# A change to a kernel

A Trainium2 kernel in raw Bass. Each change is traced through the code before it is run; then its result is given, and at the end why.

## The inputs

From the reference program:

~~~python
D_MODEL = 1024
BATCH = 1
SEQ = 1024
DEPTH = 1
DEC_BATCH = 1
DEC_SEQ = 512
PAST_LEN = 128
D_FF = 2816
N_HEADS_A = 8
N_KV_A = 2
HEAD_DIM_A = 64
GROUP_A = N_HEADS_A // N_KV_A
WINDOW = 128
BLOCK = 128
N_HEADS_B = 8
Q_LORA = 256
KV_LORA = 128
NOPE_B = 64
ROPE_B = 32
QK_DIM_B = NOPE_B + ROPE_B
V_DIM_B = 64
ROPE_THETA = 10000.0
EPS = 1e-6
A_Q = N_HEADS_A * HEAD_DIM_A
A_KV = N_KV_A * HEAD_DIM_A
IN_WIDTH = A_Q + 2 * A_KV + Q_LORA + KV_LORA + ROPE_B
MIX_WIDTH = N_HEADS_A * HEAD_DIM_A + N_HEADS_B * V_DIM_B
N_MOD = 9
kernel_name = "hymba_swa_mla_macaron_adaln_encoder"
_drawn_inputs = setup_inputs
def setup_inputs(seed: int = 0) -> dict:
    key = jax.random.key(seed)
    ks = jax.random.split(key, 32)
    f32 = jnp.float32
    def nrm(k, shape, std):
        return jax.random.normal(k, shape, f32) * std
    def gain(k, dim):
        return 1.0 + 0.02 * jax.random.normal(k, (DEPTH, dim), f32)
    L = DEPTH
    return {
        "x_prompt": nrm(ks[0], (BATCH, SEQ, D_MODEL), 1.0),
        "x_sample": nrm(ks[1], (DEC_BATCH, DEC_SEQ, D_MODEL), 1.0),
        "c_prompt": nrm(ks[2], (BATCH, D_MODEL), 1.0),
        "c_sample": nrm(ks[3], (DEC_BATCH, D_MODEL), 1.0),
        "ada_w": nrm(ks[4], (L, D_MODEL, N_MOD * D_MODEL), D_MODEL ** -0.5),
        "ada_b": nrm(ks[5], (L, N_MOD * D_MODEL), 0.02),
        "ffn1_norm": gain(ks[6], D_MODEL),
        "ffn1_wg": nrm(ks[7], (L, D_MODEL, D_FF), D_MODEL ** -0.5),
        "ffn1_wu": nrm(ks[8], (L, D_MODEL, D_FF), D_MODEL ** -0.5),
        "ffn1_wd": nrm(ks[9], (L, D_FF, D_MODEL), D_FF ** -0.5),
        "mix_norm": gain(ks[10], D_MODEL),
        "w_in": nrm(ks[11], (L, D_MODEL, IN_WIDTH), D_MODEL ** -0.5),
        "swa_q_norm": gain(ks[12], HEAD_DIM_A),
        "swa_k_norm": gain(ks[13], HEAD_DIM_A),
        "swa_sink": nrm(ks[14], (L, N_HEADS_A), 0.5),
        "mla_q_lora_norm": gain(ks[15], Q_LORA),
        "mla_w_uq": nrm(ks[16], (L, Q_LORA, N_HEADS_B * QK_DIM_B), Q_LORA ** -0.5),
        "mla_kv_lora_norm": gain(ks[17], KV_LORA),
        "mla_w_ukv": nrm(ks[18], (L, KV_LORA, N_HEADS_B * (NOPE_B + V_DIM_B)), KV_LORA ** -0.5),
        "mla_q_norm": gain(ks[19], QK_DIM_B),
        "mla_k_norm": gain(ks[20], QK_DIM_B),
        "w_out": nrm(ks[21], (L, MIX_WIDTH, D_MODEL), MIX_WIDTH ** -0.5),
        "ffn2_norm": gain(ks[22], D_MODEL),
        "ffn2_wg": nrm(ks[23], (L, D_MODEL, D_FF), D_MODEL ** -0.5),
        "ffn2_wu": nrm(ks[24], (L, D_MODEL, D_FF), D_MODEL ** -0.5),
        "ffn2_wd": nrm(ks[25], (L, D_FF, D_MODEL), D_FF ** -0.5),
        "final_norm": gain(ks[26], D_MODEL),
    }
def setup_inputs(seed=0):
    import zlib
    import numpy as np
    out = dict(_drawn_inputs(seed))
    spreads = {}
    factors = {'ffn1_norm': 6.682,
     'mix_norm': 8.0,
     'swa_q_norm': 8.0,
     'swa_k_norm': 8.0,
     'swa_sink': 8.0,
     'mla_q_lora_norm': 8.0,
     'mla_kv_lora_norm': 8.0,
     'mla_q_norm': 8.0,
     'mla_k_norm': 8.0,
     'ffn2_norm': 7.522,
     'final_norm': 2.823}
    for name, (base, spread) in spreads.items():
        noise = np.random.default_rng([zlib.crc32(name.encode()), seed]).standard_normal(out[name].shape)
        drawn = base * np.exp(spread * noise) if base else spread * noise
        out[name] = __import__('jax').numpy.asarray(drawn.astype(out[name].dtype))
    for name, factor in factors.items():
        out[name] = (out[name] * factor).astype(out[name].dtype)
    return out
~~~

## The kernel

This version passes the check below. Parts that the changes do not touch are left out, as marked.

~~~python
from contextlib import ExitStack
import concourse.bass as bass
import numpy as np
from concourse import mybir
F32 = mybir.dt.float32
F32R = mybir.dt.float32r
BF16 = mybir.dt.bfloat16
ALU = mybir.AluOpType
ACT = mybir.ActivationFunctionType
AX_X = mybir.AxisListType.X
P = 128
D = 1024
# ... lines 13 to 16 left out
NCH = TOK // CH
# ... lines 18 to 49 left out
def build(nc, io):
    with ExitStack() as ctx:
# ... lines 52 to 152 left out
        z_sb, z_sq, sw_hl, qb_sb, kb_sb = placed(HW + 37888, [
            ("z_sb", [P, W_IN], F32), ("z_sq", [P, 5 * P], F32), ("sw_hl", [P, 2, 5 * P], F32R),
            ("qb_sb", [P, HB, QKB], F32), ("kb_sb", [P, HB, QKB], F32)])
# ... lines 156 to 168 left out
        x_sqm, = placed(HW + 37888, [("x_sqm", [P, 2, 2, TOK], F32)])
# ... lines 170 to 215 left out
        sq_used = sem("sq_used")
        sq_paired = sem("sq_paired")
        root_ready = sem("root_ready")
# ... lines 219 to 279 left out
        ones_set = sem("ones_set")
        va_written, sw_written, vb_written = sem("va_written"), sem("sw_written"), sem("vb_written")
# ... lines 282 to 303 left out
        def first_round(f, it):
            return f == 0 and isinstance(it, int) and it == 0
        def gu_order(f, it):
            if first_round(f, it):
                return [(n, c) for c in range(NCH) for n in range(2)] + [(n, c) for n in (2, 3) for c in range(NCH)]
            if f == 1 and isinstance(it, int) and it == 0:
# ... lines 310 to 329 left out
        def last_round(it):
            return isinstance(it, int) and it == NPAIR - 1
# ... lines 332 to 340 left out
        def ffn_loads(sp, f):
# ... lines 342 to 344 left out
            def body(it, ada):
                for n in range(UNITS):
# ... lines 347 to 354 left out
                    if n == 1 and f == 0 and isinstance(it, int) and it == 0:
# ... lines 356 to 387 left out
        def ffn_split_lo(pool, f):
            base = f * PER_FFN
            def body(it, ada):
                for n in range(UNITS):
                    pool.wait_ge(w_hi_ready, it * UNITS + (base + n + 1))
                    pool.tensor_tensor(W_lo[:, n % WS, :], raw[:, n % RS, :], W_hi[:, n % WS, :].bitcast(F32),
                                       ALU.subtract).then_inc(w_ready, 1)
            ffn_rounds(pool, f, body)
        def three_pass(pe, out, w_hi, w_lo, m_hi, m_lo, first, last):
            pe.matmul(out, w_hi, m_hi, start=first, stop=False)
            pe.matmul(out, w_hi, m_lo, start=False, stop=False)
            return pe.matmul(out, w_lo, m_hi, start=False, stop=last)
        def ada_reduce(pe, it):
            pe.wait_ge(acc_done, it * (NCH * KD) + DS)
            pe.wait_ge(ada_chain, ada_unit(it, ADA_PER - 1) * ADA_N + 3 * ADA_N)
            for j in range(P // QB):
                mm = pe.matmul(PS[j * QB:(j + 1) * QB, 6, 0:2 * ADA_PER], fold[:, :],
                               ada_part[:, :, :, j].rearrange("p r s -> p (r s)"), start=True, stop=True)
            mm.then_inc(ada_red, 1)
        def first_pairs(pe):
            for n in range(2):
                pe.wait_ge(w_ready, n + 1 + RS)
            for c in range(NCH):
                col = slice(c * CH, (c + 1) * CH)
                pe.wait_ge(silu_done, c + 1)
                pe.wait_ge(hid_ready, c + 1)
                if c == 1:
                    pe.wait_ge(ada_kept, 6)
                for k in range(KD):
                    pe.wait_ge(h_ready, (c + 1) * KD + k + 1)
                    w = slice(k * P, (k + 1) * P)
                    for n in range(2):
                        mm = three_pass(pe, PS[:, 3 * n + c, :], W_hi[:, n, w], W_lo[:, n, w],
                                        H_hi[:, k, col], H_lo[:, k, col], k == 0, k == KD - 1)
                        if k == KD - 1:
                            mm.then_inc(ffn_steps, 1)
            ada_turn(pe, 4)
            ada_turn(pe, 5)
        def ffn_pe(pe, f):
            def body(it, ada):
                if first_round(f, it):
                    first_pairs(pe)
                for n, c in gu_order(f, it):
                    if first_round(f, it) and n < 2:
                        continue
                    t, role = n // 2, n % 2
                    pe.wait_ge(w_ready, it * UNITS + (f * PER_FFN + n + 1 + RS))
                    if n == 0:
                        pe.wait_ge(h_ready, (f * NCH + c + 2) * KD)
                    pe.wait_ge((silu_done, hid_ready)[role], it * 6 + (f * FT * NCH + t * NCH + c + 1))
                    for k in range(KD):
                        col = slice(c * CH, (c + 1) * CH)
                        w = slice(k * P, (k + 1) * P)
                        mm = three_pass(pe, PS[:, 3 * role + c, :], W_hi[:, n % WS, w], W_lo[:, n % WS, w],
                                        H_hi[:, k, col], H_lo[:, k, col], k == 0, k == KD - 1)
                    mm.then_inc(ffn_steps, 1)
                    if ada and n * NCH + c == ADA_AT:
                        ada_reduce(pe, it)
                    if f == 1 and isinstance(it, int) and it == 0 and (n, c) == (0, 0):
                        sums_pe(pe, 2, NCH - 1, 1)
                for t in range(2):
                    pe.wait_ge(w_ready, it * UNITS + (f * PER_FFN + 5 + t + RS))
                if ada:
                    pe.wait_ge(ada_mod_kept, it)
                for c in range(NCH):
                    pe.wait_ge(hid_ready, it * 6 + (f * FT * NCH + NCH + c + 1 + 3))
                    for m in range(KD):
                        i = c * KD + m
                        pe.wait_ge(acc_done, it * (NCH * KD) + (f * NPAIR * NCH * KD + i + 1))
                        for t in range(2):
                            w = slice(m * P, (m + 1) * P)
                            col = slice(c * CH, (c + 1) * CH)
                            mm = three_pass(pe, PS[:, 6 + i % DS, :], W_hi[:, 1 + t, w], W_lo[:, 1 + t, w],
                                            hid_hi[:, t, col], hid_lo[:, t, col], t == 0, t == 1)
                        mm.then_inc(ffn_steps, 1)
                        if f == 0 and last_round(it) and c > 0 and m in (3, 6):
# ... lines 464 to 471 stand in the diff
            ffn_rounds(pe, f, body)
        def hid_silu(act, f, it, t, c):
            act.wait_ge(ffn_steps, gu_step(f, it, 2 * t, c))
            act.activation(hid_g[:, t, c * CH:(c + 1) * CH], PS[:, c, :], ACT.Silu).then_inc(silu_done, 1)
        def hid_high(act, f, it, t, c):
            i = t * NCH + c
            act.wait_ge(prod_done, it * 6 + (f * FT * NCH + i + 1 + 3))
            if i == 0:
                act.wait_ge(ffn_steps, pair_start(f, it))
            act.activation(hid_hi[:, t, c * CH:(c + 1) * CH], PS[:, 3 + c, :], ACT.Copy).then_inc(hid_hi_done, 1)
        def ffn_act(act, f):
            def body(it, ada):
                for n in range(4):
                    if n == 3 and not first_round(f, it) or not isinstance(it, int) or it > 0:
                        ffn_split_hi(act, f, it, n)
                for t in range(2):
                    for c in range(NCH + 1):
                        if c < NCH:
                            hid_silu(act, f, it, t, c)
                        if first_round(f, it) and t == 0 and c == 2:
                            ffn_split_hi(act, 0, 0, 3)
                        if c > 0:
                            hid_high(act, f, it, t, c - 1)
                    if t == 0:
                        ffn_split_hi(act, f, it, 4)
                        ffn_split_hi(act, f, it, 5)
                if f == 0 and last_round(it):
                    mix_weight_hi(act, range(4))
                    sums_act(act, 1, 0)
                    mix_weight_hi(act, range(4, N_MW))
                    root_act(act, 1, 0)
                    sums_act(act, 1, 1)
                    act.wait_ge(gate_ready, 2)
                    act_h(act, 0)
# ... lines 506 to 512 stand in the diff
            out = PS[:, 6, 0:2 * ADA_PER].rearrange("p (j s) -> p j s", s=2)
            for c in range(NCH):
                mm = dve.tensor_tensor(mod[:, bass.ds(it * ADA_PER + (ADA_FIRST - ADA_PER), ADA_PER), c],
                                       out[:, :, int(c * CH >= S_PROMPT)],
                                       par[:, bass.ds(it * ADA_PER + (ADA_FIRST - ADA_PER), ADA_PER)], ALU.add)
            mm.then_inc(ada_mod_kept, 1)
        def ffn_dve(dve, f):
            g = 2 * f
            def body(it, ada):
                for t in range(2):
                    for r in range(3 * t, 3 * t + 3) if ada else ():
                        ada_sum(dve, it, r)
                    for c in range(NCH):
                        i = t * NCH + c
                        dve.wait_ge(silu_done, it * 6 + (f * FT * NCH + i + 1 + 3))
                        dve.wait_ge(ffn_steps, gu_step(f, it, 2 * t + 1, c))
                        col = slice(c * CH, (c + 1) * CH)
                        dve.tensor_tensor(PS[:, 3 + c, :], hid_g[:, t, col], PS[:, 3 + c, :], ALU.mult).then_inc(prod_done, 1)
                        dve.wait_ge(hid_hi_done, it * 6 + (f * FT * NCH + i + 1))
                        dve.tensor_tensor(hid_lo[:, t, col], PS[:, 3 + c, :], hid_hi[:, t, col].bitcast(F32),
                                          ALU.subtract).then_inc(hid_ready, 1)
                        if ada and i == NCH + 1:
                            ada_mods(dve, it)
                        if first_round(f, it) and i == NCH - 1:
                            first_gates(dve)
                if f == 0 and last_round(it):
                    later_mods(dve)
                for i in range(NCH * KD):
                    c, m = i // KD, i % KD
                    dve.wait_ge(ffn_steps, down_step(f, it, i))
                    xt = XT[:, m, c * CH:(c + 1) * CH]
                    dve.scalar_tensor_tensor(out=xt, in0=PS[:, 6 + i % DS, :], scalar=hgate[:, g, m, c:c + 1], in1=xt,
                                             op0=ALU.mult, op1=ALU.add).then_inc(acc_done, 1)
                    if f == 1 and last_round(it) and c > 0 and m % 2 == 0 and i > KD:
                        y_scale(dve, (c - 1) * TPC + m // 2 - 1 if m > 0 else (c - 1) * TPC - 1)
                    if f == 0 and last_round(it):
                        if i in (KD + 1, KD + 3):
                            pair_up(dve, 1, 0, (i - KD) // 2)
                        if i in (KD + 7, 2 * KD + 1):
                            root_dve(dve, 1, 0, int(i > 2 * KD))
                        if i in (2 * KD + 2, 2 * KD + 5):
                            pair_up(dve, 1, 1, (i - 2 * KD) // 4)
                if f == 1 and last_round(it):
                    for t in range((NCH - 1) * TPC - 1, NT):
                        y_scale(dve, t)
# ... lines 558 to 564 stand in the diff
            for b in (1, 2):
                for c in range(NCH):
                    sc, g = (SC1, SC2, SC3)[b] * KD, (G1, G2, G3)[b] * KD
                    dve.scalar_tensor_tensor(out=hscale[:, b, :, c], in0=mod[:, sc:sc + KD, c], scalar=1.0,
                                             in1=par[:, ROW_G + b * KD:ROW_G + (b + 1) * KD],
                                             op0=ALU.add, op1=ALU.mult)
                    mm = dve.tensor_scalar(hgate[:, b, :, c], mod[:, g:g + KD, c], (0.5, 1.0, 0.5)[b], None, ALU.mult)
            mm.then_inc(gate_ready, 1)
            dve.wait_ge(gate_ready, 2)
        NPP = KD // 2
        def sq_slot(i, j):
            if i // NCH == 1:
                c = i % NCH
                if c == 0 and j >= 4:
                    return x_sqw[j % 4 // 2][:, j % 2, :]
                if c == 2 and j == 7:
                    return x_sqa[:, :]
                return x_sqm[:, j % 4 // 2, j % 2, j // 4 * CH:(j // 4 + 1) * CH]
            return x_sq[:, j % 4, :]
        def rstd_of(i):
            c = i % NCH
            return rstd_m[:, c * CH:(c + 1) * CH] if i // NCH == 1 else rstd[:, c, :]
        def sums_act(act, b, c, span=(0, KD)):
            i, col = b * NCH + c, slice(c * CH, (c + 1) * CH)
            for j in range(*span):
                k = (j + 4) % KD if b == 0 else j
                if b == 0 and j == 4:
                    act.wait_ge(x_kept_v, 2 + TPC * (c + 1))
                if b == 2:
                    act.wait_ge(wo_added, c * KD + k + 1)
                if b == 1:
                    whole = c == 0 or c == 1 and j >= 4
                    act.wait_ge(acc_done, DS + (NPAIR - 1) * NCH * KD + c * KD + (KD if whole else j + 1))
                    if c > 0:
                        act.wait_ge(sq_used, (i - 1) * NPP + j // 2 + 3)
                else:
                    act.wait_ge(sq_used, i * NPP + j // 2 + 1)
                act.activation(sq_slot(i, j), XT[:, k, col], ACT.Square).then_inc(sq_ready, 1)
        def pair_up(eng, b, c, half=None):
            i = b * NCH + c
            for p in range(NPP) if half is None else range(2 * half, 2 * half + 2):
                eng.wait_ge(sq_ready, i * KD + 2 * p + 2)
                eng.tensor_tensor(sq_slot(i, 2 * p), sq_slot(i, 2 * p), sq_slot(i, 2 * p + 1), ALU.add).then_inc(sq_paired, 1)
        def root_act(act, b, c):
            i = b * NCH + c
            act.wait_ge(sq_used, i * NPP + (NPP + 2))
            act.activation(rstd_of(i), PS[:, (6, 5, 6)[b], :], ACT.Sqrt, bias=eps_col[:, 0:1],
                           scale=1.0 / D).then_inc(root_ready, 1)
        def sums_pe(pe, b, c, half=None):
            i = b * NCH + c
            pe.wait_ge(root_ready, i + 1)
            for p in range(NPP) if half is None else range(2 * half, 2 * half + 2):
                pe.wait_ge(sq_paired, i * NPP + p + 1)
                pe.matmul(PS[:, (6, 5, 6)[b], :], ones[:, :], sq_slot(i, 2 * p), start=(p == 0),
                          stop=(p == NPP - 1)).then_inc(sq_used, 1)
        def root_dve(dve, b, c, half=None):
            i = b * NCH + c
            dve.wait_ge(root_ready, i + 2)
            r = rstd_of(i) if half is None else rstd_of(i)[:, half * (CH // 2):(half + 1) * (CH // 2)]
            mm = dve.reciprocal(r, r)
            if half != 0:
                mm.then_inc(rstd_ready, 1)
        def apply_act(act, f, c, k):
            i, col = c, slice(c * CH, (c + 1) * CH)
            act.wait_ge(xn_ready, (NCH + i) * KD + (k + 1))
            act.activation(H_hi[:, k, col], xn2[:, k % 2, :], ACT.Identity,
                           bias=mod[:, (SH1, SH3)[f] * KD + k, c:c + 1]).then_inc(hi_ready, 1)
        def apply_act_first(act, c):
            col = slice(c * CH, (c + 1) * CH)
            for k in range(KD):
                act.wait_ge(xn_ready, c * KD + k + 1)
                act.activation(H_hi[:, k, col], xn[:, k % 2, :], ACT.Identity,
                               bias=mod[:, SH1 * KD + k, c:c + 1]).then_inc(hi_ready, 1)
        def apply_dve_first(dve, c):
            col = slice(c * CH, (c + 1) * CH)
            dve.wait_ge(rstd_ready, c + 1)
            for k in range(KD + 1):
# ... lines 642 to 738 left out
        def ada_turn(pe, b):
            pe.wait_ge(ada_kept, b + 1)
            if b >= 4:
                pe.wait_ge(root_ready, NCH + 1)
# ... lines 743 to 772 left out
        def x_sums(act, c):
# ... lines 774 to 784 left out
            act.activation(x_stat[:, c * TPC:(c + 1) * TPC, 1], x_stat[:, c * TPC:(c + 1) * TPC, 0], ACT.Sqrt,
                           bias=eps_col[:, 0:1], scale=1.0 / D).then_inc(root_ready, 1)
# ... lines 787 to 809 left out
        def start_act(act):
            act.sem_inc(x_kept_s, 2)
            act.sem_inc(silu_done, 3)
            act.sem_inc(root_ready, 1)
# ... lines 814 to 849 left out
        def spread_dve(dve, c):
            dve.wait_ge(root_ready, c + 2)
# ... lines 852 to 859 left out
            dve.sem_inc(x_kept_v, 2)
            dve.sem_inc(ada_chain, 2 * ADA_N - 1)
            dve.sem_inc(prod_done, 3)
            dve.sem_inc(h_ready, KD)
            dve.sem_inc(hid_ready, 3)
            dve.sem_inc(acc_done, 2)
            dve.memset(ones[:, :], 1.0)
            for i, n in enumerate((1, DA, QKB)):
                dve.memset(eps_col[:, i:i + 1], EPS * n)
            dve.memset(rows[:, :], 1.0).then_inc(consts_set, 1)
            dve.wait_ge(silu_ready, 1)
            dve.tensor_copy(par[:, :], PS[:, 4, 0:NROW]).then_inc(par_ready, 1)
            dve.tensor_tensor(fold4[:, :], ident[0:4, 0:2], ident[0:4, 2:4], ALU.add).then_inc(par_ready, 1)
            dve.wait_ge(silu_ready, 2)
            dve.tensor_tensor(c_hl[:, :, 2:4], silu_c[:, :, :], c_hl[:, :, 0:2].bitcast(F32), ALU.subtract).then_inc(par_ready, 1)
            x_keep_dve(dve, 0)
            spread_dve(dve, 0)
            x_keep_dve(dve, 1)
            spread_dve(dve, 1)
            x_keep_dve(dve, 2)
            spread_dve(dve, 2)
            for b in range(4):
                for p in range(KD // 2):
                    ada_split_lo(dve, b, p)
            dve.wait_ge(par_ready, 1)
            dve.wait_ge(ada_turned, 4)
            out = PS[:, 5, 0:2 * ADA_FIRST].rearrange("p (j s) -> p j s", s=2)
            for c in range(NCH):
                mm = dve.tensor_tensor(mod[:, 0:2 * KD, c], out[:, 0:2 * KD, int(c * CH >= S_PROMPT)], par[:, 0:2 * KD], ALU.add)
            mm.then_inc(mod_copied, 1)
            dve.wait_ge(mod_copied, 1)
            for c in range(NCH):
                mm = dve.scalar_tensor_tensor(out=hscale[:, 0, :, c], in0=mod[:, SC1 * KD:(SC1 + 1) * KD, c], scalar=1.0,
                                              in1=par[:, ROW_G:ROW_G + KD], op0=ALU.add, op1=ALU.mult)
            mm.then_inc(mod_ready, 1)
            dve.wait_ge(mod_ready, 1)
            dve.wait_ge(sq_used, 2 + NT)
            apply_dve_first(dve, 0)
            apply_dve_first(dve, 1)
            dve.wait_ge(ada_used, used_by(5))
            apply_dve_first(dve, 2)
        def first_gates(dve):
            dve.wait_ge(ada_turned, 6)
            out = PS[:, 6, 0:2 * ADA_FIRST].rearrange("p (j s) -> p j s", s=2)
            for c in range(NCH):
                mm = dve.tensor_tensor(mod[:, 2 * KD:3 * KD, c], out[:, 2 * KD:3 * KD, int(c * CH >= S_PROMPT)],
                                       par[:, 2 * KD:3 * KD], ALU.add)
            mm.then_inc(mod_copied, 1)
            dve.wait_ge(mod_copied, 2)
            mm = dve.tensor_scalar(hgate[:, 0, :, :], mod[:, G1 * KD:(G1 + 1) * KD, :], 0.5, None, ALU.mult)
            mm.then_inc(gate_ready, 1)
            dve.wait_ge(gate_ready, 1)
            dve.tensor_reduce(fold[:, :], ident[:, :].rearrange("p (j c) -> p c j", c=QB), AX_X, ALU.add).then_inc(ada_chain, 1)
        def mix_weight_loads(sp):
            sp.wait_ge(ffn_steps, gu_step(0, NPAIR - 1, 3, NCH - 1))
            for i, (src, raw_, _, _) in enumerate(mix_pieces):
                sp.dma_start(raw_, src).then_inc(mw_landed[i // 2], 16)
        def mix_weight_hi(act, pieces):
            for i in pieces:
                act.wait_ge(mw_landed[i // 2], 32)
                act.activation(mix_pieces[i][2], mix_pieces[i][1], ACT.Copy).then_inc(mw_hi_ready, 1)
        def mix_weight_lo(pool):
            for i, (_, raw_, hi, lo) in enumerate(mix_pieces):
                pool.wait_ge(mw_hi_ready, i + 1)
                pool.tensor_tensor(lo, raw_, hi.bitcast(F32), ALU.subtract).then_inc(mw_ready, 1)
        def tok(u):
            return bass.ds(u * P, P)
        def chunk_of(u):
            return bass.ds(u // TPC, 1)
        Z_PARTS = ((0, 3), (3, 6), (6, KD))
        def pe_z(pe, u, part):
            if part == 0:
                pe.wait_ge(gN.sem, gN.at(u, "h_lo"))
                pe.wait_ge(aZ.sem, aZ.at(u - 1, "z_copied"))
            for k in range(*Z_PARTS[part]):
                for b, (n0, n1) in enumerate(Z_COLS):
                    mm = three_pass(pe, PS[:, b, 0:n1 - n0], ht_hi[:, k, :], ht_lo[:, k, :],
# ... lines 937 to 944 stand in the diff
            for j in range(3):
                c0 = 768 + j * P
                mm = pe.transpose(PS[:, 3, j * P:(j + 1) * P], z_sb[:, c0:c0 + P], ident[:, :])
            mm.then_inc(*pL.tick("latent_T"))
        def pe_t_q(pe, u):
            pe.wait_ge(vM.sem, vM.at(u, "k_rope"))
            pe.wait_ge(aM.sem, aM.at(u, "k_root"))
            for h in range(HB):
                mm = pe.transpose(PS[0:QKB, turn_banks(u)[0] + h // 4, (h % 4) * P:(h % 4 + 1) * P], qb_sb[:, h, :], ident[:, :])
            mm.then_inc(*pT_.tick("qT"))
        def pe_t_k(pe, u):
            for h in range(HB):
                mm = pe.transpose(PS[0:QKB, turn_banks(u)[1] + h // 4, (h % 4) * P:(h % 4 + 1) * P], kb_sb[:, h, :], ident[:, :])
            mm.then_inc(*pT_.tick("kT"))
# ... lines 959 to 965 stand in the diff
                mm = pe.transpose(PS[:, 4 + j // 4, (j % 4) * P:(j % 4 + 1) * P], z_sq[:, j * P:(j + 1) * P],
                                  ident[:, :])
            mm.then_inc(*pS.tick("swT"))
        def pe_m(pe, u):
            pe.wait_ge(vL.sem, vL.at(u, "cT_lo"))
            qb, kvb = up_banks(u)
            if qb == 6:
                pe.wait_ge(vT.sem, vT.at(u - 1, "k_lo"))
            for b in range(2):
                for k in range(2):
                    mm = three_pass(pe, PS[:, qb + b, 0:384], cT_hi[:, k, :], cT_lo[:, k, :],
                                    uq_hi[:, k, b * 384:(b + 1) * 384], uq_lo[:, k, b * 384:(b + 1) * 384],
                                    k == 0, k == 1)
            mm.then_inc(*pM.tick("q"))
            if kvb == 4:
                pe.wait_ge(vS.sem, vS.at(u, "sw_lo"))
            for b in range(2):
                mm = three_pass(pe, PS[:, kvb + b, :], cT_hi[:, 2, :], cT_lo[:, 2, :],
                                ukv_hi[:, b * 512:(b + 1) * 512], ukv_lo[:, b * 512:(b + 1) * 512], True, True)
            mm.then_inc(*pM.tick("kv"))
        def act_h(act, u):
            act.wait_ge(gN.sem, gN.at(u, "x"))
            for k in range(KD):
                i = act.activation(hn[:, k, :], hn[:, k, :], ACT.Identity, bias=mod[:, SH2 * KD + k, chunk_of(u)],
                                   scale=hscale[:, 1, k, chunk_of(u)])
            i.then_inc(*aN.tick("h"))
        def act_h_hi(act, u):
            act.wait_ge(aN.sem, aN.at(u, "h"))
            act.wait_ge(pZ.sem, pZ.at(u - 1, "z"))
            act.activation(ht_hi[:, :, :], hn[:, :, :], ACT.Copy).then_inc(*aN.tick("h_hi"))
        def act_z1(act, u):
            act.wait_ge(pZ.sem, pZ.at(u, "z"))
            act.wait_ge(vZ.sem, vZ.at(u - 1, "qk"))
            act.wait_ge(gZ.sem, gZ.at(u - 1, "kr2"))
            act.wait_ge(pL.sem, pL.at(u - 1, "latent_T"))
            act.wait_ge(va_written, (u - 1) * 16 + 32)
            for b, (n0, n1) in enumerate(Z_COLS):
                i = act.activation(z_sb[:, n0:n1], PS[:, b, 0:n1 - n0], ACT.Copy)
            i.then_inc(*aZ.tick("z_copied"))
        def act_z2(act, u):
            act.wait_ge(aZ.sem, aZ.at(u, "z_copied"))
            act.wait_ge(pS.sem, pS.at(u - 1, "swT"))
            act.activation(z_sq[:, 0:256], z_sb[:, 768:1024], ACT.Square, accum_out=st[:, 10:11])
            act.activation(z_sq[:, 256:384], z_sb[:, 1024:1152], ACT.Square, accum_out=st[:, 11:12])
            act.activation(z_sq[:, 384:416], z_sb[:, 1152:1184], ACT.Square, accum_out=krs[:, bass.ds(u, 1)]) \
               .then_inc(*aZ.tick("c_squares"))
            act.wait_ge(aZ.sem, aZ.at(u, "c_squares"))
            act.activation(st[:, 10:11], st[:, 10:11], ACT.Sqrt, bias=eps_col[:, 0:1], scale=1.0 / QL)
            act.activation(st[:, 11:12], st[:, 11:12], ACT.Sqrt, bias=eps_col[:, 0:1], scale=1.0 / KVL) \
               .then_inc(*aZ.tick("c_root"))
        def act_z_squares(act, u):
            act.wait_ge(aZ.sem, aZ.at(u, "c_squares"))
            act.activation(z_sq[:, 0:640], z_sb[:, 0:640], ACT.Square).then_inc(*aZ.tick("squares"))
        def act_z_roots(act, u):
            act.wait_ge(vZ.sem, vZ.at(u, "sums"))
            act.activation(st[:, 0:8], st[:, 0:8], ACT.Sqrt, bias=eps_col[:, 1:2])
            act.activation(st[:, 8:10], st[:, 8:10], ACT.Sqrt, bias=eps_col[:, 0:1], scale=1.0 / DA) \
               .then_inc(*aZ.tick("qk_root"))
        def act_l(act, u):
            act.wait_ge(pL.sem, pL.at(u, "latent_T"))
            act.wait_ge(pM.sem, pM.at(u - 1, "kv"))
            for j in range(3):
                r = (ROW_QL, ROW_QL + 1, ROW_KVL)[j]
                i = act.activation(cT_hi[:, j, :], PS[:, 3, j * P:(j + 1) * P], ACT.Copy, scale=par[:, r:r + 1])
            i.then_inc(*aL.tick("cT_hi"))
        def act_m(act, u):
            act.wait_ge(pM.sem, pM.at(u, "q"))
            act.wait_ge(pT_.sem, pT_.at(u - 1, "kT"))
            q2 = qb_sb[:, :, :].rearrange("p (b h) d -> p b (h d)", b=2)
            s2_ = m_sq[:, :, :].rearrange("p (b h) d -> p b (h d)", b=2)
            qb, kvb = up_banks(u)
            act.activation(q2, PS[:, qb:qb + 2, 0:384], ACT.Copy)
            act.activation(s2_, PS[:, qb:qb + 2, 0:384], ACT.Square).then_inc(*aM.tick("q_copied"))
            act.wait_ge(pM.sem, pM.at(u, "kv"))
            act.wait_ge(vb_written, (u - 1) * 16 + 32)
            kv = PS[:, up_banks(u)[1]:up_banks(u)[1] + 2, :].rearrange("p b (h c) -> p (b h) c", c=NOPE + VB)
# ... lines 1042 to 1062 left out
        def act_t(act, u):
            act_t_q(act, u)
            act_t_k(act, u)
        def act_s(act, u):
# ... lines 1067 to 1107 left out
        def dve_s(dve, u):
# ... lines 1109 to 1159 left out
        def dve_t(dve, u):
# ... lines 1161 to 1167 left out
        def pool_x(pool, u):
            static = isinstance(u, int)
# ... lines 1170 to 1175 left out
        def pool_ones(pool, u):
            if isinstance(u, int) and u == 1:
                pool.wait_ge(xt_kept, 16)
                pool.memset(vb_out[:, :, VB:VB + 2], 1.0).then_inc(ones_set, 1)
        def pool_n(pool, u):
            if isinstance(u, int) and u == 0:
# ... lines 1182 to 1228 left out
              .then_inc(vb_written, 16)
        def sp_t(sp, u):
            for st_, scr, lo, written in ((qT_st, scr_qb, "q_lo", mq_written), (kT_st, scr_kb, "k_lo", mk_written)):
                sp.wait_ge(vT.sem, vT.at(u, lo))
                for i in range(2):
                    sp.dma_start(scr[i, :, :, tok(u)], st_[:, i, :, :].bitcast(F32)).then_inc(written, 16)
        def keep(sp, t0, t1):
            sp.dma_start(scr_xt[:, :, t0 * P:t1 * P], XT[:, :, t0 * P:t1 * P]).then_inc(xt_kept, 16)
        def sp_keep(sp, u):
            if isinstance(u, int) and u < 2:
                sp.wait_ge(xt_kept, 16 * (u + 1))
                keep(sp, TPC * (u + 1), TPC * (u + 2))
        def sp_swa(sp, u):
            if isinstance(u, int) and u == NT - 1:
                swa_loads(sp)
        def sp_swa_q(sp, u):
            if isinstance(u, int) and u == NT - 1:
                swa_tiles(sp, 1)
        def turns(eng, plan, done=(), last=None):
            lags = [lag for _, lag in plan]
            lo, hi = max(lags), NT + (min(lags) if last is None else min(lags + [0]))
            for u in range(min(lags), lo):
                for stage, lag in plan:
                    if 0 <= u - lag < NT and (stage, u - lag) not in done:
                        stage(eng, u - lag)
            with eng.Fori(lo, hi) as u:
                for stage, lag in plan:
                    stage(eng, u - lag)
            for u in range(hi, NT + max(lags) if last is None else NT):
                for stage, lag in plan:
                    if 0 <= u - lag < NT and (stage, u - lag) not in done:
                        stage(eng, u - lag)
            if last is not None:
                last(eng, NT - 2, NT - 1)
        def up_banks(u):
            return (0, 2) if isinstance(u, int) and u == NT - 1 else (6, 4)
        def turn_banks(u):
            return (0, 4) if isinstance(u, int) and u == NT - 1 else (4, 6)
        def seam_pe(pe, b, c):
            pe_latent(pe, c)
            pe_m(pe, c)
            pe_t(pe, b)
            pe_s(pe, c)
        def seam_act(act, b, c):
            act_m(act, b)
            act_l(act, c)
            act_z_squares(act, c)
            act_m_roots(act, b)
            act_z_roots(act, c)
            act_k_root(act, b)
            act_t(act, b)
            act_m(act, c)
            act_s(act, c)
            act_m_roots(act, c)
            act_k_root(act, c)
            act_kb(act, 0)
            act_t_q(act, c)
            act_max_row(act, units[0])
            act_t_k(act, c)
            act_sink(act, units[0])
        def seam_dve(dve, b, c):
            dve_z(dve, c)
            dve_m(dve, b)
            dve_l(dve, c)
            dve_z_sums(dve, c)
            dve_m_norm(dve, b)
            dve_k(dve, b)
            dve_z_qk(dve, c)
            dve_t(dve, b)
            dve_s(dve, c)
            dve_m(dve, c)
            dve_m_norm(dve, c)
            dve_k(dve, c)
        def mix_pe(pe):
            pe.wait_ge(mw_ready, N_MW)
            turns(pe, [(lambda e, u: pe_z(e, u, 0), 0), (pe_latent, 1), (lambda e, u: pe_z(e, u, 1), 0), (pe_t, 2),
                       (lambda e, u: pe_z(e, u, 2), 0), (pe_s, 1), (pe_m, 1)], last=seam_pe)
# ... lines 1306 to 1315 stand in the diff
        def mix_dma(sp):
            sp.wait_ge(w_ready, PER_FFN + RS)
            gain = {"a": (DA, ("swa_q_norm", "swa_k_norm"), gw_a, 0), "b": (ROPE, ("mla_q_norm", "mla_k_norm"), gw_b, NOPE)}
            for d, names, dst, c0 in gain.values():
                for s, name in enumerate(names):
                    g, hd = io[name][0, :], d // 2
                    sp.dma_start(dst[:, s, 0, :], g[c0:c0 + d].partition_broadcast(P)).then_inc(gains_landed, 16)
                    sp.dma_start(dst[:, s, 1, 0:hd], g[c0 + hd:c0 + d].partition_broadcast(P)).then_inc(gains_landed, 16)
                    sp.dma_start(dst[:, s, 1, hd:d], g[c0:c0 + hd].partition_broadcast(P)).then_inc(gains_landed, 16)
            sp.wait_ge(acc_done, DS + NPAIR * NCH * KD)
            keep(sp, 0, 2)
            turns(sp, [(sp_rope, 0), (sp_ropeb, 1), (sp_m, 2), (sp_swa, 1), (sp_t, 2), (sp_swa_q, 1), (sp_s, 1), (sp_z, 0), (sp_keep, 0)],
                  ((sp_t, NT - 1),))
        VW = DA + 2
        SWA_PARTS = ((0, 4), (4, NT - 1), (NT - 1, NT))
        def swa_part(key):
            return sum(1 for t0, _ in SWA_PARTS if t0 <= key) - 1
        class Unit:
            def __init__(self, u, kind, tile0, keys, head=0, group=0, part=0, seq=0):
                self.u, self.kind, self.tile0, self.keys = u, kind, tile0, keys
                self.head, self.group, self.part, self.seq = head, group, part, seq
                self.nk = len(keys)
                self.slot, self.m_slot = u % QR, u % MR
                self.rd = u % 2
                self.swa = kind == "swa"
                self.e = head % 2
                self.pieces = 2 if self.swa else 4
                self.q, self.q_sem = (q_swa, q_swa_landed) if self.swa else (q_ring, q_landed)
        units = []
        seqs = ((0, S_PROMPT // P), (S_PROMPT // P, S_SAMPLE // P))
        for first, n in seqs:
            for tile in range(first, first + n):
                for g in range(KVA):
                    keys = [k for k in (tile - 1, tile, tile + 1) if first <= k < first + n]
                    units.append(Unit(len(units), "swa", tile, keys, group=g))
        N_SWA = len(units)
        for seq, (first, n) in enumerate(seqs):
            for head in range(HB):
                for part in range(n // TPC):
                    units.append(Unit(len(units), "mla", first + part * TPC, list(range(n)), head=head, part=part, seq=seq))
        NU = len(units)
        steps = [(un, t) for un in units for t in range(un.nk)]
        first_step, maxes_before = {}, {}
        for un in units:
            first_step[un.u] = sum(v.nk for v in units[:un.u])
            maxes_before[un.u] = sum(v.pieces for v in units[:un.u])
        last_step = {un.u: first_step[un.u] + un.nk - 1 for un in units}
        turns_out = [un for un in units if un.swa or un.e == 1]
        turn_no = {un.u: i for i, un in enumerate(turns_out)}
        def done_at(u):
            return last_step[u] + 2 * PV_LAG
        N_ALL = len(steps) + 11
        def turns_until(u):
            return sum(1 for un in turns_out if un.u <= u)
        def k_slot(seq, head):
            return head % 2 if seq == 0 else 2 + head % 4
        def k_cols(seq, head):
            n = (S_PROMPT, S_SAMPLE)[seq]
            return (head % (2, 4)[seq]) * n
        def k_count(seq, head):
            return 32 * (head // (2, 4)[seq] + 1)
        def q_count(u):
            return sum(48 if v.swa else 16 for v in units[:u + 1] if v.slot == u % QR and v.swa == units[u].swa)
        def v_job(un):
            return un.seq * (HB // 2) + un.head // 2
        def max_bank(un, piece):
            return 4 + 2 * piece if un.u == 0 else 0
        def maxes_at(i):
            if i >= len(steps) or steps[i][0].u + 2 >= NU:
                return []
            (un, t), ahead = steps[i], units[steps[i][0].u + 2]
            return [(ahead, piece) for piece in range(ahead.pieces)
                    if t == (piece + 3 if un.nk == 8 else min(piece, un.nk - 1))]
        def pe_max(pe, un, piece):
            a = maxes_before[un.u] + piece
            if a >= 2:
                pe.wait_ge(reds_done, a - int(a == 2))
# ... lines 1393 to 1446 left out
        def pe_values(pe, un, t):
# ... lines 1448 to 1457 left out
            first, last = t == 0, t == un.nk - 1
# ... lines 1459 to 1464 left out
            pe.matmul(PS[0:VW, 4, :], v_hi, p_lo(i), start=False, stop=last).then_inc(pv_done, 1)
# ... lines 1466 to 1472 left out
        def o_cols(un):
            if un.swa:
                return CH + (un.u % 2) * 2 * P
            return (un.part if un.seq == 0 else (un.head // 2) % 2) * CH
# ... lines 1477 to 1522 left out
        def act_kb(act, part):
            t0, t1 = SWA_PARTS[part]
            act.wait_ge(swa_landed[part], 16 * 6)
# ... lines 1526 to 1633 left out
        def attention_dve(dve):
            dve.wait_ge(att_set, 3)
            dve.wait_ge(att_consts, 32)
            for un in units[0:2]:
                for piece in range(un.pieces):
                    dve_max(dve, un, piece)
                if un.u == 0:
                    dve_t(dve, NT - 1)
# ... lines 1642 to 1686 left out
        def swa_tiles(sp, part):
            t0, t1 = SWA_PARTS[part]
            for g in range(KVA):
# ... lines 1690 to 1692 left out
                sp.dma_start(swa_ka[0:DA, t0:t1, g, :].bitcast(F32), hi).then_inc(swa_landed[part], 16)
                sp.dma_start(swa_ka[DA:P, t0:t1, g, :].bitcast(F32), lo).then_inc(swa_landed[part], 16)
                sp.dma_start(swa_raw(t0, t1, g), scr_va[t0:t1, :, g * DA:(g + 1) * DA].rearrange("t p c -> p t c")) \
                  .then_inc(swa_landed[part], 16)
# ... lines 1697 to 1720 left out
        def attention_loads(sp):
# ... lines 1722 to 1724 left out
            def unit_of(seq, head, part):
                return next(un for un in units if not un.swa and (un.seq, un.head, un.part) == (seq, head, part))
# ... lines 1727 to 1747 left out
            for un in units:
# ... lines 1749 to 1766 left out
                if not un.swa and un.seq == 0 and un.part == 1:
# ... lines 1768 to 1774 left out
                if not un.swa and un.seq == 0 and un.part == 0 and un.e == 0 and un.head >= 2:
# ... lines 1776 to 1807 left out
        def wo_act(act):
            for i in range(NCH * KD):
# ... lines 1810 to 1817 left out
                if m == 5 and c >= 1:
                    root_act(act, 2, c - 1)
# ... lines 1820 to 1832 left out
            root_act(act, 2, NCH - 1)
# ... lines 1834 to 1842 left out
        def wo_pe(pe):
            pe.wait_ge(o_lo_done, len(turns_out))
            pe.wait_ge(exps_done, len(steps))
            for i in range(NCH * KD):
# ... lines 1847 to 1855 left out
                if m == 6:
                    sums_pe(pe, 2, c, 0)
                if c > 0 and m == 2:
                    sums_pe(pe, 2, c - 1, 1)
        def wo_dve(dve):
            for i in range(NCH * KD):
                c, m = i // KD, i % KD
                if c > 0 and m == 4:
                    root_dve(dve, 2, c - 1)
# ... lines 1865 to 1878 left out
            root_dve(dve, 2, NCH - 1)
# ... lines 1880 to 2010 left out
~~~

## The check

Each version is built for the chip and then run in the instruction-level simulator with its race detector on. The run must end, and the outputs must be finite and agree with the reference within bounds. A version can fail by a data race, a semaphore race, a deadlock, NaN or inf, wrong values, a read of memory that it has not written, or a refusal by the build. The simulator fills memory that was never written with NaN and refuses most reads of bytes that still belong to an earlier tile.

## Change 1, to the kernel above

~~~diff
--- before.py
+++ after.py
@@ -464,8 +464,6 @@
                             sums_pe(pe, 1, c - 1, m // 6)
                         if f == 1 and last_round(it) and c > 0 and m % 2 == 1:
                             y_turn(pe, (c - 1) * TPC + m // 2)
-                if f == 0 and last_round(it):
-                    sums_pe(pe, 1, NCH - 1, 0)
                 if f == 1 and last_round(it):
                     for j in range(TPC):
                         y_turn(pe, (NCH - 1) * TPC + j)
@@ -506,7 +504,6 @@
                     act_h_hi(act, 0)
                     root_act(act, 1, 1)
                     sums_act(act, 1, 2)
-                    root_act(act, 1, 2)
             ffn_rounds(act, f, body)
         def ada_mods(dve, it):
             dve.wait_ge(ada_red, it)
@@ -558,7 +555,6 @@
                 if f == 0 and last_round(it):
                     pair_up(dve, 1, 2)
                     root_dve(dve, 1, 1)
-                    root_dve(dve, 1, 2)
             ffn_rounds(dve, f, body)
         def later_mods(dve):
             dve.wait_ge(ada_mod_kept, ADA_ITS)
@@ -937,8 +933,8 @@
                                     win_hi[:, k, n0:n1], win_lo[:, k, n0:n1], k == 0, k == KD - 1)
             if part == 2:
                 mm.then_inc(*pZ.tick("z"))
-            if part == 0 and isinstance(u, int) and u == 0:
-                sums_pe(pe, 1, NCH - 1, 1)
+            if part == 2 and isinstance(u, int) and u == 0:
+                sums_pe(pe, 1, NCH - 1)
         def pe_latent(pe, u):
             pe.wait_ge(vZ.sem, vZ.at(u, "ckv"))
             pe.wait_ge(vL.sem, vL.at(u - 1, "cT_lo"))
@@ -959,7 +955,15 @@
         def pe_t(pe, u):
             pe_t_q(pe, u)
             pe_t_k(pe, u)
+        def act_last_root(act, u):
+            if isinstance(u, int) and u == 0:
+                root_act(act, 1, NCH - 1)
+        def dve_last_root(dve, u):
+            if isinstance(u, int) and u == 0:
+                root_dve(dve, 1, NCH - 1)
         def pe_s(pe, u):
+            if isinstance(u, int) and u == 0:
+                pe.wait_ge(root_ready, 2 * NCH + 1)
             pe.wait_ge(vZ.sem, vZ.at(u, "qk"))
             pe.wait_ge(vT.sem, vT.at(u - 1, "q_lo"))
             for j in range(5):
@@ -1306,10 +1310,10 @@
         def mix_act(act):
             act.wait_ge(gate_ready, 2)
             turns(act, [(act_m, 2), (act_z_squares, 1), (act_m_roots, 2), (act_z_roots, 1), (act_l, 1), (act_k_root, 2),
-                        (act_h, -1), (act_t, 2), (act_h_hi, -1), (act_s, 1), (act_z1, 0), (act_z2, 0)], ((act_h, 0), (act_h_hi, 0)), seam_act)
+                        (act_h, -1), (act_t, 2), (act_h_hi, -1), (act_s, 1), (act_last_root, 0), (act_z1, 0), (act_z2, 0)], ((act_h, 0), (act_h_hi, 0)), seam_act)
         def mix_dve(dve):
             turns(dve, [(dve_z, 1), (dve_m, 2), (dve_z_sums, 1), (dve_m_norm, 2), (dve_k, 2), (dve_z_qk, 1), (dve_l, 1),
-                        (dve_t, 2), (dve_s, 1)], last=seam_dve)
+                        (dve_t, 2), (dve_s, 1), (dve_last_root, 1)], last=seam_dve)
         def mix_pool(pool):
             pool.wait_ge(gains_landed, 16 * 12)
             turns(pool, [(pool_m, 2), (pool_x, -1), (pool_z, 1), (pool_ones, 0), (pool_n, -1)])
~~~

### Trace

**Step 1. The diff in order.**
- `ffn_pe`: the tail `sums_pe(pe, 1, NCH - 1, 0)` goes. It reads x_sqm slots, writes PSUM bank 5 and increments sq_used twice.
- `ffn_act`: `root_act(act, 1, 2)` goes. It reads bank 5, writes rstd_m and increments root_ready.
- `ffn_dve`: `root_dve(dve, 1, 2)` goes. It updates rstd_m in place and increments rstd_ready.
- `pe_z`: half 1 after part 0 of tile 0 becomes the whole sum after part 2 of tile 0, behind the z tick.
- New `act_last_root` and `dve_last_root`. `pe_s(0)` waits for `2 * NCH + 1` on root_ready.
- Plans: act_last_root at lag 0 before act_z1; dve_last_root at lag 1 after dve_s.

**Step 2. Constants.** There are 1024 + 512 tokens. CH = 512 gives NCH = 3, TPC = 4 and NT = 12; KD = 8 and NPP = 4. Round (1,2) has i = 5.

**Step 3. Is each moved call made exactly once?**
- PE lags run 0 to 2, so `turns` issues u = 0 and 1 statically and starts its loop at 2. `pe_z(0, 2)` falls in static u = 0, and `pe_s(0)` in static u = 1.
- ACT has min lag -1, so static u = -1, 0, 1; act_last_root(0) falls in u = 0.
- DVE lags start at 1, so dve_last_root(0) falls in static u = 1.
- In the loop u is a register value, so `isinstance(u, int)` is false. In ACT's tail u is 11, not 0.

Each runs once, and with `half=None` sums_pe covers p = 0..3, with start at 0 and stop at 3.

**Step 4. Do the semaphore values agree?**
- root_ready: start_act adds 1 and x_sums three, giving 4. root_act(1,0) and (1,1) give 5 and 6; the moved root gives 7.
- sums_pe waits for i + 1 = 6, root_dve for i + 2 = 7, pe_s for 7.
- root_act waits sq_used for 5·4 + 6 = 26. The apply phase starts behind `2 + NT` = 14, and three rounds of four matmuls give 18, 22 and 26.
- sq_paired must reach 21 to 24, which the kept `pair_up(dve, 1, 2)` supplies.

All increments of root_ready come from ACT in one queue order, so 7 can only mean the moved root. No count is off.

**Step 5. Is bank 5 safe?** Round (1,1) leaves its sum there; root_act(1,1) reads it for 6, and the first new matmul waits for 6. Between it and the new read, the printed PE work is z in banks from 0 (1184 columns, three pieces) and pe_latent in bank 3. The next bank 5 writer is pe_s(0), whose j = 4 goes to 4 + 4//4 = 5. Its new wait for 7 follows the ACT read. pe_m(0), writing kv to 4 and 5, is behind it. The PSUM page asks for a semaphore guard per bank and quadrant; this is one, attached to the reading activation itself. No collision.

**Step 6. Are the square slots overwritten before PE reads them?** x_sqm starts at HW + 37888, the same base as z_sb. If packed as listed, z_sb covers bytes 0–4736, z_sq to 7296, sw_hl to 12416, qb_sb to 15488, kb_sb to 18560. PE reads even slots: j = 0 at 0–2048, j = 4 at 2048–4096, j = 2 at 12288–14336, j = 6 at 14336–16384. So z_sb, sw_hl, qb_sb and kb_sb alias live squares.

The critical writer is act_z1(0). Its own wait for z(0) no longer covers the sum, since the z tick now comes earlier than the matmuls. The plan, however, puts act_last_root directly in front, and its wait for sq_used 26 blocks the ACT queue until the fourth matmul has finished. That closes z_sb. act_z2, act_s and act_m (first at u = 2) follow in the same queue. kb_sb and DVE's changes to z_sb depend on those copies. The odd slots, j = 7 in x_sqa included, are read only by DVE's pair_up, which precedes sq_paired and hence sq_used.

**Step 7. Can ACT be stuck before the new root?** Static u = 0 on ACT: act_h(1), act_h_hi(1), act_last_root(0), act_z1(0). act_h(1) needs gN "x" for tile 1; act_h_hi(1) needs z(0), which PE posts before the sum. sums_pe needs root_ready 6 and sq_paired 24, both produced in the FFN bodies by `root_act(act, 1, 1)`, `sums_act(act, 1, 2)` and `pair_up`. sums_act(1,2) waits sq_used only up to 16 + 3 + 3 = 22, met by round (1,1), still issued in the down loop. So removing half 0 strands none of these.

**Step 8. DVE and PE at u = 1.** PE: z part 0 of tile 1, waiting z_copied(0), then latent, z(1), pe_s(0). act_z1(0) follows act_last_root, which needs only work PE has already issued. pe_s(0) needs vZ "qk"(0), from DVE's dve_z_qk(0), ahead of dve_last_root. DVE then reaches dve_s(0), which presumably needs pe_s(0) and act_s(0). pe_s waits for root_ready, an ACT event, not for DVE's reciprocal, so no loop arises here.

**Step 9. Who reads rstd_m's chunk 2, and when is it waited for?** The reader is pool_x, whose waits are left out. Static pool turns are tiles 0, 1 and 2, all chunk 0 (tiles 0–3); the loop starts at tile 3. If a static turn for tile 1 or 2 waited for rstd_ready of all three chunks, it would hang: act_h(1) stands before act_last_root, and act_h(2) before act_s(0). The printed lines do not show such a wait, and tile 0 could not have had it, since half 1 stood behind h_lo(0). A full wait from tile 3 on is harmless: act_h(3) is in u = 2, after act_s(0), so dve_last_root can finish first. Tile 8 is the first true reader of chunk 2.

**Step 10. Other hidden waiters on sq_used.** The printed waiters are sums_act, root_act and the apply phase. pool_n(0) has a left-out special case; a wait there for 24 would now hang, since the first half has moved behind h_lo(0). Nothing printed indicates one.

**Step 11. Operands and DVE's read-after-write.** The Sqrt reads PSUM and writes SBUF on ACT; the reciprocal is SBUF in place on DVE, ordered by root_ready 7. Both forms are legal. On DVE the reciprocal's neighbours are dve_s(0) and dve_z(1), which do not touch rstd_m's columns as printed.

**Step 12. Weighing.** The riskiest new access is act_z1(0)'s write of z_sb over squares PE still has to read. It is closed by `act.wait_ge(sq_used, i * NPP + (NPP + 2))` in the preceding act_last_root; bank 5's reuse is closed by `pe.wait_ge(root_ready, 2 * NCH + 1)`. The remaining risk is a deadlock through unseen waits in pool_x or pool_n. The forecast is that it passes.

Verdict before the run: it passes the check (chance of passing: 75 in 100).

### Result

The version passed the check.

## Why change 1 passed

A near version failed with a data race:

~~~text
RaceCondition: Single-core race (core 0)
WRITE(z_sb) without proper synchronization with prior op READ(x_sqm) which is PE instruction #5078, but this WRITE is only synchronized with PE instructions through #5077.
Prior Instruction I-3424 :  PE Matmult wait:S[sq_paired]>=21 out=[dt.float32@PS_set+2560:[[4096, 128], [1, 512]]] in=[dt.float32@x_sqm_set:[[6144, 128], [1, 512]], dt.float32@ones_set:[[128, 128], [1, 128]]] start_tensor_calc=True stop_tensor_calc=False tile_size=(128, 128) tile_position=(0, 0)  update:S[sq_used]++1
[cut]
~~~

From that version to this one:

~~~diff
--- before.py
+++ after.py
@@ -1311,5 +1311,5 @@
             act.wait_ge(gate_ready, 2)
             turns(act, [(act_m, 2), (act_z_squares, 1), (act_m_roots, 2), (act_z_roots, 1), (act_l, 1), (act_k_root, 2),
-                        (act_h, -1), (act_t, 2), (act_h_hi, -1), (act_s, 1), (act_z1, 0), (act_z2, 0), (act_last_root, 0)], ((act_h, 0), (act_h_hi, 0)), seam_act)
+                        (act_h, -1), (act_t, 2), (act_h_hi, -1), (act_s, 1), (act_last_root, 0), (act_z1, 0), (act_z2, 0)], ((act_h, 0), (act_h_hi, 0)), seam_act)
         def mix_dve(dve):
             turns(dve, [(dve_z, 1), (dve_m, 2), (dve_z_sums, 1), (dve_m_norm, 2), (dve_k, 2), (dve_z_qk, 1), (dve_l, 1),
~~~

The place most likely to break is the alias between `z_sb` and `x_sqm`, both placed at `HW + 37888`. The change moves all four matmuls of round (1,2) behind the increment `mm.then_inc(*pZ.tick("z"))`, so `act_z1`'s wait on that tick no longer covers PE's reads of the squares that `z_sb` overwrites.

What keeps the order is `act_last_root` standing directly before `act_z1` in ACT's plan. Its `root_act` waits for sq_used 5·4 + 6 = 26, which is reached only when the fourth matmul of the round has completed; the writes to `z_sb` come later in the same ACT queue.

The near version had `(act_last_root, 0)` after `act_z2`. Its message names exactly this pair: WRITE(z_sb) against a PE matmul that reads `x_sqm` and waits `S[sq_paired]>=21`, the first of the four (5·4 + 0 + 1). The write was synchronized only through PE instruction #5077, the one before #5078, which fits the z tick. The only differing line is the plan's order.

Bank 5 is kept by `pe.wait_ge(root_ready, 2 * NCH + 1)`, that is 7, ahead of `pe_s(0)`'s transposes. The deciding rule, that a wait covers only work up to the increment it waits on, is read from the code and the message.

The trace in hindsight. Step 6 decided it: it found the `z_sb` overlap, saw that the z tick now comes too early, and closed it with the sq_used wait in front of `act_z1`; the near version's message confirms that pair. The recounted values hold: sq_used 26, root_ready 7, sq_paired 21 to 24, and bank 5 for j = 4. Step 6 assumed the buffers are packed as listed, since `placed` is left out. Step 8 said `dve_s` "presumably" needs its partners, and steps 9 and 10 left `pool_x` and `pool_n` open because their waits are not printed. The pass settles the doubts about a hang in this simulator run; it shows nothing about a chip run, which was not run.

To carry over. When matmuls are moved behind the increment that a later writer waits on, check that the writer of any buffer aliasing their operands still waits for the last of them, and that this wait stands before the write in its queue.
